# A change to a kernel

A Trainium2 kernel in Tile. Each change is traced through the code before it is run; then its result is given, and at the end why.

## The inputs

From the reference program:

~~~python
D_MODEL = 2048
BATCH = 1
SEQ = 512
DEPTH = 1
DIFF_HEADS = 8
DIFF_D = 64
NSA_HEADS = 8
NSA_KV = 2
NSA_GROUP = NSA_HEADS // NSA_KV
NSA_DK = 128
NSA_DV = 128
CMP_LEN = 32
CMP_STRIDE = 16
CMP_HIDDEN = 256
SLC_LEN = 64
SLC_TOPK = 16
WINDOW = 512
N_BUCKETS = 32
MAX_DISTANCE = 128
D_FF = 5632
CONV_W = 3
Q_BLOCK = 128
EPS = 1e-6
NEG = -1e30
FORCE = 1e30
TINY = 1e-30
DIFF_QK = DIFF_HEADS * 2 * DIFF_D
DIFF_V = DIFF_HEADS * 2 * DIFF_D
NSA_Q = NSA_HEADS * NSA_DK
NSA_K = NSA_KV * NSA_DK
NSA_V = NSA_KV * NSA_DV
N_GATES = NSA_HEADS * 3
SPLIT_SIZES = (DIFF_QK, DIFF_QK, DIFF_V, NSA_Q, NSA_K, NSA_V, NSA_K, NSA_V, NSA_K, NSA_V, N_GATES)
IN_COLS = 2 * DIFF_QK + DIFF_V + NSA_Q + 3 * (NSA_K + NSA_V) + N_GATES
MIX_WIDTH = DIFF_HEADS * 2 * DIFF_D + NSA_HEADS * NSA_DV
kernel_name = 'hybrid_diffattn_nsa_convglu_block'
_drawn_inputs = setup_inputs
def setup_inputs(seed: int = 0) -> dict:
    key = jax.random.key(seed)
    ks = jax.random.split(key, 24)
    f32 = jnp.float32
    def nrm(k, shape, scale):
        return jax.random.normal(k, shape, f32) * scale
    def gain(k, shape):
        return 1.0 + 0.05 * jax.random.normal(k, shape, f32)
    return {
        'x': nrm(ks[0], (BATCH, SEQ, D_MODEL), 1.0),
        'pre_mix_norm': gain(ks[1], (DEPTH, D_MODEL)),
        'w_in': nrm(ks[2], (DEPTH, D_MODEL, IN_COLS), D_MODEL ** -0.5),
        'lambda_q1': nrm(ks[3], (DEPTH, DIFF_D), 0.1),
        'lambda_k1': nrm(ks[4], (DEPTH, DIFF_D), 0.1),
        'lambda_q2': nrm(ks[5], (DEPTH, DIFF_D), 0.1),
        'lambda_k2': nrm(ks[6], (DEPTH, DIFF_D), 0.1),
        'diff_subln': gain(ks[7], (DEPTH, 2 * DIFF_D)),
        'cmp_pos_k': nrm(ks[8], (DEPTH, CMP_LEN, NSA_DK), 0.1),
        'cmp_pos_v': nrm(ks[9], (DEPTH, CMP_LEN, NSA_DV), 0.1),
        'cmp_k_w1': nrm(ks[10], (DEPTH, CMP_LEN * NSA_DK, CMP_HIDDEN), (CMP_LEN * NSA_DK) ** -0.5),
        'cmp_k_w2': nrm(ks[11], (DEPTH, CMP_HIDDEN, NSA_DK), CMP_HIDDEN ** -0.5),
        'cmp_v_w1': nrm(ks[12], (DEPTH, CMP_LEN * NSA_DV, CMP_HIDDEN), (CMP_LEN * NSA_DV) ** -0.5),
        'cmp_v_w2': nrm(ks[13], (DEPTH, CMP_HIDDEN, NSA_DV), CMP_HIDDEN ** -0.5),
        'rel_bias': nrm(ks[14], (N_BUCKETS, DIFF_HEADS + NSA_HEADS), 0.5),
        'w_out': nrm(ks[15], (DEPTH, MIX_WIDTH, D_MODEL), MIX_WIDTH ** -0.5),
        'post_mix_norm': gain(ks[16], (DEPTH, D_MODEL)),
        'pre_ffn_norm': gain(ks[17], (DEPTH, D_MODEL)),
        'w_up': nrm(ks[18], (DEPTH, D_MODEL, 2 * D_FF), D_MODEL ** -0.5),
        'conv_w': nrm(ks[19], (DEPTH, CONV_W, 2 * D_FF), CONV_W ** -0.5),
        'conv_b': nrm(ks[20], (DEPTH, 2 * D_FF), 0.01),
        'w_down': nrm(ks[21], (DEPTH, D_FF, D_MODEL), D_FF ** -0.5),
        'post_ffn_norm': gain(ks[22], (DEPTH, D_MODEL)),
    }
def setup_inputs(seed=0):
    import zlib
    import numpy as np
    out = dict(_drawn_inputs(seed))
    spreads = {}
    factors = {'lambda_q2': 8.0, 'cmp_pos_k': 8.0, 'conv_b': 6.92}
    for name, (base, spread) in spreads.items():
        noise = np.random.default_rng([zlib.crc32(name.encode()), seed]).standard_normal(out[name].shape)
        drawn = base * np.exp(spread * noise) if base else spread * noise
        out[name] = __import__('jax').numpy.asarray(drawn.astype(out[name].dtype))
    for name, factor in factors.items():
        out[name] = (out[name] * factor).astype(out[name].dtype)
    return out
~~~

## The kernel

This version passes the check below.

~~~python
import math
from collections import deque
from contextlib import ExitStack
import numpy as np
import concourse.bass as bass
import concourse.tile as tile
import concourse.bacc as bacc
from concourse import mybir
from concourse.bass_utils import run_bass_kernel_spmd
from concourse.masks import make_identity
F = mybir.dt.float32
R = mybir.dt.float32r
AF = mybir.ActivationFunctionType
OP = mybir.AluOpType
AX = mybir.AxisListType
D = 2048
S = 512
KC = D // 128
NT = S // 128
DH = 8
NH = 8
NKV = 2
DFF = 5632
NJ = DFF // 128
NBLK = 31
EPS = 1e-6
TINY = 1e-30
NEG = -1e30
NB = 32
RW = 640
GROUP = 4
LAM_INIT = 0.8 - 0.6 * math.exp(-0.3 * 0)
GC = math.sqrt(2.0 / math.pi)
V_GPRE = 0
V_SUB = 16
V_POSK = 17
V_POSV = 49
V_CW = 81
V_CB = V_CW + 3 * 88
V_N = V_CB + 88
NSLOT = 38
PARK = 14
LAG = 3
def body(ctx, tc, xT, x, vecs, lam4, tab, onehot, cmpm, wst, wdv, wvs, wvg, w1, w2, wo, wu, wd,
         gpost, gffn, gpff, out):
    nc = tc.nc
    cp = ctx.enter_context(tc.tile_pool(name="consts", bufs=1))
    wp = ctx.enter_context(tc.tile_pool(name="weights", bufs=1))
    sp = ctx.enter_context(tc.tile_pool(name="slots", bufs=1))
    st = ctx.enter_context(tc.tile_pool(name="stats", bufs=1))
    pp = ctx.enter_context(tc.tile_pool(name="psum", bufs=1, space=bass.MemoryType.PSUM))
    dp = ctx.enter_context(tc.tile_pool(name="dram", bufs=1, space=bass.MemoryType.DRAM))
    ctx.enter_context(tc.manual_schedule())
    V, A, P, T = nc.vector, nc.scalar, nc.gpsimd, nc.tensor
    def slot(dt=F):
        return sp.tile([128, 512], dt, name="s", tag="s", bufs=NSLOT)
    def bank():
        return pp.tile([128, 512], F, name="b", tag="b", bufs=8)
    def stat(n=4):
        return st.tile([128, 16], F, name="st", tag="st", bufs=24)[:, :n]
    def mm(o, a, b, start, stop):
        T.matmul(o, a, b, start=start, stop=stop, skip_group_check=True)
    H = cp.tile([128, 2, KC, 512], R, name="H")
    ident = cp.tile([128, 128], F, name="ident")
    vec = cp.tile([128, V_N], F, name="vec")
    half = cp.tile([128, 4], F, name="half")
    gates = cp.tile([128, NT, 24], F, name="gates")
    rstd = cp.tile([128, NT], F, name="rstd")
    rstd_b = cp.tile([128, 512], F, name="rstd_b")
    neglam = cp.tile([128, 1], F, name="neglam")
    sub8 = cp.tile([128, 1], F, name="sub8")
    cmk = cp.tile([128, 2, 128], F, name="cmk")
    w2h = cp.tile([128, 2, 2, 128], R, name="w2h")
    w2l = cp.tile([128, 2, 2, 128], R, name="w2l")
    kch = cp.tile([128, NKV, 32], R, name="kch")
    kcl = cp.tile([128, NKV, 32], R, name="kcl")
    vch = cp.tile([32, NKV, 128], R, name="vch")
    vcl = cp.tile([32, NKV, 128], R, name="vcl")
    rv = dp.tile([16, RW], F, name="rv")
    rows_b = dp.tile([16, 128, RW], F, name="rows_b")
    park = dp.tile([PARK, 128, 512], F, name="park")
    xpark = dp.tile([S, D], F, name="xpark")
    pending = deque()
    flying = []
    pace = {"rate": 2.0, "credit": 0.0, "now": 0}
    def step():
        now = pace["now"] = pace["now"] + 1
        if now % 2:
            run = [f for f in flying if f[1] >= 2 and now - f[2] >= (LAG if f[1] == 2 else 1)]
        else:
            run = [f for f in flying if f[1] == 1]
            if pending:
                run.insert(0, [pending.popleft(), 0, now])
                flying.append(run[0])
        for f in run:
            f[0][f[1]]()
            f[1] += 1
            f[2] = now
        flying[:] = [f for f in flying if f[1] < len(f[0])]
    def tick():
        pace["credit"] += pace["rate"]
        while pace["credit"] >= 1.0:
            pace["credit"] -= 1.0
            step()
    def flush():
        while pending or flying:
            step()
    def nothing():
        pass
    def split(hi, lo, src):
        A.activation(hi, src, AF.Copy)
        V.tensor_tensor(lo, src, hi.bitcast(F), OP.subtract)
    def rms(ss, n, width):
        V.tensor_scalar(ss, ss, 1.0 / width, EPS, op0=OP.mult, op1=OP.add)
        P.tensor_tensor(ss, ss, half[:, :n], OP.pow)
    units = []
    def unit(src, n, mms, prep=None, after=None, start=None):
        units.append(dict(src=src, n=n, mms=mms, prep=prep, after=after, start=start))
    def stationary(srcs, evac, start=None):
        box = {}
        nh = len(srcs)
        per = KC // nh
        for k, src in enumerate(srcs):
            def mms(hi, lo, k=k):
                if k == 0:
                    box["b"] = bank()
                b = box["b"]
                for c in range(per):
                    cc = k * per + c
                    h = hi[:, c * 128:(c + 1) * 128]
                    mm(b, h, H[:, 0, cc], cc == 0, False)
                    mm(b, h, H[:, 1, cc], False, False)
                    mm(b, lo[:, c * 128:(c + 1) * 128], H[:, 0, cc], False, cc == KC - 1)
                    if c % 2:
                        yield
            unit(src, per * 128, mms, start=start if k == 0 else None,
                 after=(lambda: evac(box["b"])) if k == nh - 1 else None)
    def moving(srcs, width, nch, evac, prep=None, start=None, before=None):
        box = {}
        c0 = 0
        for k, (src, n) in enumerate(zip(srcs, nch)):
            def mms(hi, lo, c0=c0, n=n, k=k):
                if k == 0:
                    box["b"] = [bank() for _ in range(NT)]
                h3 = hi[:, :n * width].rearrange("p (c w) -> p c w", w=width)
                l3 = lo[:, :n * width].rearrange("p (c w) -> p c w", w=width)
                for c in range(n):
                    cc = c0 + c
                    if before:
                        before(cc)
                    for t in range(NT):
                        b = box["b"][t][:, :width]
                        ts = slice(t * 128, (t + 1) * 128)
                        mm(b, H[:, 0, cc, ts], h3[:, c], cc == 0, False)
                        mm(b, H[:, 0, cc, ts], l3[:, c], False, False)
                        mm(b, H[:, 1, cc, ts], h3[:, c], False, cc == KC - 1)
                        if t % 2:
                            yield
            last = k == len(srcs) - 1
            unit(src, n * width, mms, prep=(lambda part, c0=c0: prep(c0, part)) if prep else None,
                 start=start if k == 0 else None, after=(lambda: evac(box["b"])) if last else None)
            c0 += n
    xraw = {}
    def load_x(c0, n):
        for c in range(c0, c0 + n):
            xraw[c] = slot()
            nc.sync.dma_start(xraw[c], xT[c])
    def split_x(c0, n):
        for c in range(c0, c0 + n):
            g = vec[:, V_GPRE + c:V_GPRE + c + 1]
            A.activation(H[:, 0, c], xraw[c], AF.Copy, scale=g)
            V.scalar_tensor_tensor(H[:, 1, c], xraw[c], g, H[:, 0, c].bitcast(F), op0=OP.mult, op1=OP.subtract)
            del xraw[c]
    xsum = st.tile([128, NT, 4], F, name="xsum")
    def x_square(t, q):
        box = {}
        def get():
            box["x"] = slot()
            nc.sync.dma_start(box["x"], x[t * 128:(t + 1) * 128, q * 512:(q + 1) * 512])
        def square():
            A.activation(box["x"], box["x"], AF.Square, accum_out=xsum[:, t, q:q + 1])
        return [get, nothing, nothing, nothing, square]
    def x_rstd():
        V.tensor_reduce(rstd, xsum, axis=AX.X, op=OP.add)
        rms(rstd, 4, D)
    def x_bcast():
        b = bank()
        for t in range(NT):
            T.transpose(b[:, t * 128:(t + 1) * 128], rstd[:, t:t + 1].to_broadcast([128, 128]), ident)
        A.activation(rstd_b, b, AF.Copy)
    def tables():
        tb = st.tile([33, 16], F, name="tb")
        oh = sp.tile([33, RW], F, name="oh", tag="pt", bufs=4)
        nc.gpsimd.dma_start(tb[:NB], tab)
        V.memset(tb[NB:NB + 1], NEG)
        nc.gpsimd.dma_start(oh, onehot)
        l4 = st.tile([128, 4, 64], F, name="l4")
        nc.gpsimd.dma_start(l4, bass.AP(tensor=lam4.tensor, offset=lam4.offset, ap=[[0, 128], [64, 4], [1, 64]]))
        nc.gpsimd.dma_start(cmk, cmpm)
        w2r = sp.tile([128, 2, 2, 128], F, name="s", tag="s", bufs=NSLOT)
        nc.gpsimd.dma_start(w2r, w2)
        def bias():
            r = sp.tile([16, RW], F, name="r", tag="pt", bufs=4)
            for o, n in ((0, 512), (512, RW - 512)):
                b = bank()
                T.matmul(b[:16, :n], tb, oh[:, o:o + n], start=True, stop=True)
                V.tensor_copy(r[:, o:o + n], b[:16, :n])
            nc.gpsimd.dma_start(rv, r)
            nc.gpsimd.dma_start(rows_b, bass.AP(tensor=rv.tensor, offset=rv.offset,
                                                ap=[[RW, 16], [0, 128], [1, RW]]))
        def lam():
            pr = st.tile([128, 2, 64], F, name="pr")
            V.tensor_tensor(pr, l4[:, 0:4:2], l4[:, 1:4:2], OP.mult)
            ls = stat(2)
            V.tensor_reduce(ls, pr, axis=AX.X, op=OP.add)
            A.activation(ls, ls, AF.Exp)
            V.tensor_tensor(neglam, ls[:, 1:2], ls[:, 0:1], OP.subtract)
            V.tensor_scalar(neglam, neglam, LAM_INIT, None, op0=OP.subtract)
            V.tensor_scalar(sub8, vec[:, V_SUB:V_SUB + 1], 1.0 - LAM_INIT, None, op0=OP.mult)
            split(w2h, w2l, w2r)
            z = st.tile([128, NKV], F, name="zero")
            V.memset(z, 0.0)
            V.tensor_copy(kch[:, :, 31], z)
            V.tensor_copy(kcl[:, :, 31], z)
        return [bias, lam]
    def evac_dmajor(scale, hi, lo):
        def f(b):
            t = slot()
            V.scalar_tensor_tensor(t, b, scale, rstd_b, op0=OP.mult, op1=OP.mult)
            split(hi, lo, t)
        return f
    def evac_tok(dst):
        def f(banks, c0=0, n=512):
            for t in range(NT):
                r = rstd[:, t:t + 1]
                hi, lo = dst[t]
                A.activation(hi, banks[t][:, :n], AF.Copy, scale=r)
                V.scalar_tensor_tensor(lo, banks[t][:, :n], r, hi.bitcast(F), op0=OP.mult, op1=OP.subtract)
        return f
    OFF = [0, 128, 384, 768]
    bias_tiles = {}
    def load_bias(h):
        bt = sp.tile([128, 512], F, name="bt", tag="s", bufs=NSLOT)
        nc.gpsimd.dma_start(bt, bass.AP(tensor=rows_b.tensor, offset=rows_b.offset + h * 128 * RW + 127,
                                        ap=[[RW - 1, 128], [1, 512]]))
        bias_tiles[h] = bt
    def softmax_items(maps, bt, combine, pts):
        zs, nm, sm = {}, {}, {}
        def scores(i):
            n = 128 * (i + 1)
            qs = slice(i * 128, (i + 1) * 128)
            zs[i] = []
            m = stat(2)
            s = sm[i] = stat(2)
            bs = []
            for qh, ql, kh, kl in maps:
                b = bank()
                bs.append(b)
                mm(b[:, :n], qh[:, qs], kh[:, :n], True, False)
                mm(b[:, :n], qh[:, qs], kl[:, :n], False, False)
                mm(b[:, :n], ql[:, qs], kh[:, :n], False, True)
            for j, b in enumerate(bs):
                z = slot()
                zs[i].append(z)
                V.tensor_tensor_reduce(out=z[:, :n], in0=b[:, :n], in1=bt[:, 384 - 128 * i:384 - 128 * i + n],
                                       scale=-1.0, scalar=3e38, op0=OP.add, op1=OP.min, accum_out=m[:, j:j + 1])
                A.activation(z[:, :n], z[:, :n], AF.Exp, bias=m[:, j:j + 1], scale=-1.0, accum_out=s[:, j:j + 1])
        def norm(i):
            n = 128 * (i + 1)
            s = sm[i][:, :len(maps)]
            V.tensor_scalar(s, s, TINY, None, op0=OP.max)
            V.reciprocal(s, s)
            combine(i, n, zs[i], s)
        def turn(i):
            n = 128 * (i + 1)
            o = slice(OFF[i], OFF[i] + n)
            for z, pt in zip(zs.pop(i), pts):
                b = bank()
                for j in range(i + 1):
                    T.transpose(b[:, j * 128:(j + 1) * 128], z[:, j * 128:(j + 1) * 128], ident)
                split(pt[0][:, o], pt[1][:, o], b[:, :n])
        return [[lambda i=i: scores(i), lambda i=i: norm(i), lambda i=i: turn(i)] for i in (3, 2, 1, 0)]
    def new_pt():
        return [sp.tile([128, 1408], R, name="pt", tag="pt", bufs=4) for _ in range(2)]
    def weighted(b, vh, vl, pt, first, last):
        plan = [(0, 0, 2), (0, 2, 2), (1, 1, 2), (1, 3, 1), (2, 2, 2), (3, 3, 1)]
        for n, (j, i, w) in enumerate(plan):
            o = b[:, i * 128:(i + w) * 128]
            def view(t):
                base = OFF[i] + j * 128
                if w == 1:
                    return t[:, base:base + 128]
                d = OFF[i + 1] - OFF[i]
                return t[:, base:base + 2 * d].rearrange("p (a b) -> p a b", a=2)[:, :, :128]
            f = first and n == 0
            mm(o, vh(j), view(pt[0]), f, False)
            mm(o, vh(j), view(pt[1]), False, False)
            mm(o, vl(j), view(pt[0]), False, last and n == len(plan) - 1)
    mix = {}
    def diff_head(h, q, k, v):
        pt = new_pt()
        bt = bias_tiles.pop(h)
        maps = [(q[0][m * 64:(m + 1) * 64], q[1][m * 64:(m + 1) * 64],
                 k[0][m * 64:(m + 1) * 64], k[1][m * 64:(m + 1) * 64]) for m in range(2)]
        def combine(i, n, z, r):
            V.tensor_scalar(z[1][:, :n], z[1][:, :n], r[:, 1:2], neglam, op0=OP.mult, op1=OP.mult)
            V.scalar_tensor_tensor(z[0][:, :n], z[0][:, :n], r[:, 0:1], z[1][:, :n], op0=OP.mult, op1=OP.add)
        cl = softmax_items(maps, bt, combine, [pt])
        g, e = divmod(h, 4)
        es = slice(e * 128, (e + 1) * 128)
        box = {}
        def av():
            b = bank()
            weighted(b, lambda j: v[g][j][0][:, es], lambda j: v[g][j][1][:, es], pt, True, True)
            box["o"] = slot()
            A.activation(box["o"], b, AF.Copy)
        def sub1():
            b = box["b"] = bank()
            for t in range(NT):
                T.transpose(b[:, t * 128:(t + 1) * 128], box["o"][:, t * 128:(t + 1) * 128], ident)
            ss = box["s"] = stat()
            j = slot()
            for t in range(NT):
                A.activation(j[:, :128], b[:, t * 128:(t + 1) * 128], AF.Square, accum_out=ss[:, t:t + 1])
            rms(ss, 4, 128)
        def sub2():
            o = box["o"] = slot()
            V.tensor_tensor(o.rearrange("p (a b) -> p a b", a=4), box["b"].rearrange("p (a b) -> p a b", a=4),
                            box["s"][:, :, None].to_broadcast([128, 4, 128]), OP.mult)
        def sub3():
            b = bank()
            for t in range(NT):
                T.transpose(b[:, t * 128:(t + 1) * 128], box["o"][:, t * 128:(t + 1) * 128], ident)
            m = slot()
            A.activation(m, b, AF.Copy, scale=sub8)
            nc.gpsimd.dma_start(park[h], m)
        cl[-1] += [av, sub1, sub2, sub3]
        return cl
    def nsa_head(h, q, kk, vv):
        g = h // 4
        bt = bias_tiles.pop(DH + h)
        box = {}
        def cmp1():
            b = bank()
            kh, kl = kch[:, g], kcl[:, g]
            for t in range(NT):
                qs = slice(t * 128, (t + 1) * 128)
                o = b[:, t * 32:(t + 1) * 32]
                mm(o, q[0][:, qs], kh, True, False)
                mm(o, q[0][:, qs], kl, False, False)
                mm(o, q[1][:, qs], kh, False, True)
            z = box["z"] = slot()
            z3 = z[:, :128].rearrange("p (a b) -> p a b", a=4)
            V.tensor_tensor(z[:, :128], b[:, :128], cmk[:, 0], OP.add)
            mx = stat()
            V.tensor_reduce(mx, z3, axis=AX.X, op=OP.max)
            V.tensor_tensor(z3, z3, mx[:, :, None].to_broadcast([128, 4, 32]), OP.subtract)
            A.activation(z[:, :128], z[:, :128], AF.Exp)
        def cmp2():
            z = box["z"]
            z3 = z[:, :128].rearrange("p (a b) -> p a b", a=4)
            V.tensor_tensor(z[:, :128], z[:, :128], cmk[:, 1], OP.mult)
            s = stat()
            V.tensor_reduce(s, z3, axis=AX.X, op=OP.add)
            V.tensor_scalar(s, s, TINY, None, op0=OP.max)
            V.reciprocal(s, s)
            V.tensor_tensor(s, s, gates[:, :, h * 3], OP.mult)
            V.tensor_tensor(z3, z3, s[:, :, None].to_broadcast([128, 4, 32]), OP.mult)
        def cmp3():
            b = bank()
            for t in range(NT):
                T.transpose(b[:32, t * 128:(t + 1) * 128], box["z"][:, t * 32:(t + 1) * 32], ident)
            pc = box["pc"] = [slot(R), slot(R)]
            A.activation(pc[0][:31], b[:31], AF.Copy)
            V.tensor_tensor(pc[1][:31], b[:31], pc[0][:31].bitcast(F), OP.subtract)
        def cmp4():
            b = box["b"] = bank()
            pc = box["pc"]
            mm(b, vch[:31, g], pc[0][:31], True, False)
            mm(b, vch[:31, g], pc[1][:31], False, False)
            mm(b, vcl[:31, g], pc[0][:31], False, False)
        pts = [new_pt(), new_pt()]
        def combine(i, n, z, r):
            for br in range(2):
                V.tensor_scalar(z[br][:, :n], z[br][:, :n], r[:, br:br + 1],
                                gates[:, i, h * 3 + 1 + br:h * 3 + 2 + br], op0=OP.mult, op1=OP.mult)
        def av(br):
            es = slice((br * 2 + g) * 128, (br * 2 + g + 1) * 128)
            weighted(box["b"], lambda j: vv[j][0][:, es], lambda j: vv[j][1][:, es], pts[br], False, br == 1)
        maps = [(q[0], q[1]) + tuple(kk[br][g]) for br in range(2)]
        cl = [[cmp1, cmp2, cmp3, cmp4]] + softmax_items(maps, bt, combine, pts)
        def done():
            mix[h] = slot()
            A.activation(mix[h], box["b"], AF.Copy)
            if DH + h < PARK:
                nc.gpsimd.dma_start(park[DH + h], mix.pop(h))
        cl[-1] += [lambda: av(0), lambda: (av(1), done())]
        return cl
    make_identity(nc, ident)
    V.memset(half, -0.5)
    nc.scalar.dma_start(vec, vecs)
    bgl = tables()
    vd = [[[None, None] for _ in range(NT)] for _ in range(2)]
    hold = {}
    def start_bg0():
        pace["rate"] = 2.0
        pending.extend([nothing] for _ in range(3))
        for t in range(NT):
            for q in range(4):
                pending.append(x_square(t, q))
        pending.extend([nothing] for _ in range(4))
        pending.append([x_rstd, nothing, x_bcast])
        pending.extend([f] for f in bgl)
    for g in range(2):
        def evac(banks, g=g):
            if g == 0:
                flush()
            for t in range(NT):
                vd[g][t] = [slot(R), slot(R)]
            evac_tok(vd[g])(banks)
        moving([wdv[g * 8 + k] for k in range(8)], 512, [2] * 8, evac,
               prep=(lambda c0, part: split_x(c0 + part, 1)) if g == 0 else None,
               start=start_bg0 if g == 0 else None)
    def st_src(u):
        return [wst[2 * u], wst[2 * u + 1]]
    for h in range(DH):
        k = {}
        def evac_k(b, h=h):
            hold["k", h] = [slot(R), slot(R)]
            evac_dmajor(1.0, *hold["k", h])(b)
            load_bias(h)
        def evac_q(b, h=h):
            hold["q", h] = [slot(R), slot(R)]
            evac_dmajor(0.125, *hold["q", h])(b)
            pace["rate"] = 0.7
            pending.extend(diff_head(h, hold.pop(("q", h)), hold.pop(("k", h)), vd))
        stationary(st_src(2 * h), evac_k)
        stationary(st_src(2 * h + 1), evac_q)
    kvT = {}
    for u in range(4):
        def evac(b, u=u):
            t = kvT[u] = slot()
            V.tensor_tensor(t, b, rstd_b, OP.mult)
        stationary(st_src(16 + u), evac)
    n0 = len(units)
    kk = [[None, None], [None, None]]
    vv = [None] * NT
    for u in range(4):
        g, br = divmod(u, 2)
        def evac(b, g=g, br=br):
            kk[br][g] = [slot(R), slot(R)]
            evac_dmajor(1.0, *kk[br][g])(b)
        stationary(st_src(20 + u), evac)
    def evac_vs(banks):
        for t in range(NT):
            vv[t] = [slot(R), slot(R)]
        evac_tok([[a[:, :256], b[:, :256]] for a, b in vv])(banks, n=256)
    moving([wvs[k] for k in range(4)], 256, [4] * 4, evac_vs)
    def evac_vg(banks):
        evac_tok([[a[:, 256:], b[:, 256:]] for a, b in vv])(banks, n=256)
        hr = stat()
        V.tensor_scalar(hr, rstd, 0.5, None, op0=OP.mult)
        for t in range(NT):
            A.activation(gates[:, t], banks[t][:, 256:280], AF.Tanh, scale=hr[:, t:t + 1])
        V.tensor_scalar(gates, gates, 0.5, 0.5, op0=OP.mult, op1=OP.add)
    nch = [3, 3, 3, 3, 2, 2]
    offs = np.cumsum([0] + nch)
    moving([wvg[:, offs[k]:offs[k + 1]].rearrange("p c w -> p (c w)") for k in range(6)], 280, nch, evac_vg)
    projA = units[n0:]
    del units[n0:]
    cbox = {}
    for kv in range(2):
        for u in range(8):
            def prep(part, kv=kv, u=u):
                if part:
                    return
                bl = cbox["blk"] = slot()
                b4 = bl[:, :248].rearrange("p (l g c) -> p l g c", l=4, g=2)
                l0 = 4 * u
                pos = vec[:, (V_POSK, V_POSV)[kv] + l0:][:, :4]
                for g in range(NKV):
                    k3 = kvT[kv * 2 + g].rearrange("p (c r) -> p c r", r=16)
                    o = l0 // 16
                    v3 = k3[:, o:o + 31, l0 % 16:l0 % 16 + 4].rearrange("p c r -> p r c")
                    V.tensor_tensor(b4[:, :, g], v3, pos[:, :, None].to_broadcast([128, 4, 31]), OP.add)
                bs = cbox["bs", kv, u] = [slot(R), slot(R)]
                split(bs[0][:, :248], bs[1][:, :248], bl[:, :248])
            def mms(hi, lo, kv=kv, u=u):
                if u == 0:
                    cbox["b"] = bank()
                b = cbox["b"][:62, :256]
                bh, bl = cbox.pop(("bs", kv, u))
                for l in range(4):
                    c = slice(l * 62, (l + 1) * 62)
                    w = slice(l * 256, (l + 1) * 256)
                    mm(b, bh[:, c], hi[:, w], u == 0 and l == 0, False)
                    mm(b, bh[:, c], lo[:, w], False, False)
                    mm(b, bl[:, c], hi[:, w], False, u == 7 and l == 3)
                yield
            def after(kv=kv):
                b = cbox["b"][:62, :256]
                t = {}
                def g1():
                    h = t["h"] = slot()[:62, :256]
                    s = t["s"] = slot()[:62, :256]
                    A.activation(h, b, AF.Copy)
                    A.activation(s, h, AF.Square)
                    V.tensor_scalar(s, s, 0.044715, 1.0, op0=OP.mult, op1=OP.add)
                    V.tensor_tensor(s, s, h, OP.mult)
                    A.activation(s, s, AF.Tanh, scale=GC)
                def g2():
                    h, s = t["h"], t["s"]
                    V.scalar_tensor_tensor(h, s, 1.0, h, op0=OP.add, op1=OP.mult)
                    V.tensor_scalar(h, h, 0.5, None, op0=OP.mult)
                def g3():
                    b2 = bank()
                    for j in range(2):
                        T.transpose(b2[:, j * 64:j * 64 + 62], t["h"][:, j * 128:(j + 1) * 128], ident[:62, :62])
                    hs = t["hs"] = [slot(R), slot(R)]
                    for j in range(2):
                        o = slice(j * 62, (j + 1) * 62)
                        split(hs[0][:, o], hs[1][:, o], b2[:, j * 64:j * 64 + 62])
                def g4():
                    hh, hl = t["hs"]
                    b3 = bank()
                    if kv == 0:
                        for j in range(2):
                            o = slice(j * 62, (j + 1) * 62)
                            mm(b3[:, :62], w2h[:, 0, j], hh[:, o], j == 0, False)
                            mm(b3[:, :62], w2h[:, 0, j], hl[:, o], False, False)
                            mm(b3[:, :62], w2l[:, 0, j], hh[:, o], False, j == 1)
                        for g in range(NKV):
                            split(kch[:, g, :31], kcl[:, g, :31], b3[:, g * 31:(g + 1) * 31])
                    else:
                        for g in range(NKV):
                            r = b3[:31, g * 128:(g + 1) * 128]
                            for j in range(2):
                                o = slice(j * 62 + g * 31, j * 62 + (g + 1) * 31)
                                mm(r, hh[:, o], w2h[:, 1, j], j == 0, False)
                                mm(r, hh[:, o], w2l[:, 1, j], False, False)
                                mm(r, hl[:, o], w2h[:, 1, j], False, j == 1)
                            split(vch[:31, g], vcl[:31, g], r)
                pending.append([g1, g2, g3, g4])
            unit(w1[kv * 8 + u], 1024, mms, prep=prep, after=after if u == 7 else None)
    projB = units[n0:]
    del units[n0:]
    while projA or projB:
        if projA:
            units.append(projA.pop(0))
        if projB:
            units.append(projB.pop(0))
    for h in range(NH):
        def evac(b, h=h):
            if h == 0:
                flush()
            q = [slot(R), slot(R)]
            load_bias(DH + h)
            evac_dmajor(128.0 ** -0.5, *q)(b)
            pace["rate"] = 1.3
            pending.extend(nsa_head(h, q, kk, vv))
        stationary(st_src(24 + h), evac)
    msum = st.tile([128, NT, 4], F, name="msum")
    x2sum = st.tile([128, NT, 4], F, name="x2sum")
    mg = {}
    rows = {}
    def row(src):
        r = [slot() for _ in range(4)]
        for q in range(4):
            nc.gpsimd.dma_start(r[q], bass.AP(tensor=src.tensor, offset=src.offset + q * 512, ap=[[0, 128], [1, 512]]))
        return r
    parked = {}
    def start_out():
        pace["rate"] = 2.0
        for c in range(PARK):
            parked[c] = slot()
            nc.gpsimd.dma_start(parked[c], park[c])
    def need_mix(c):
        if c in parked:
            split(H[:, 0, c], H[:, 1, c], parked.pop(c))
        elif mix:
            flush()
            for h in sorted(mix):
                split(H[:, 0, DH + h], H[:, 1, DH + h], mix[h])
            mix.clear()
            rows["post"] = row(gpost)
    def second_norm(toks):
        def tokstages(t):
            box = {}
            def load():
                box["x"] = [slot() for _ in range(4)]
                for q in range(4):
                    nc.gpsimd.dma_start(box["x"][q], x[t * 128:(t + 1) * 128, q * 512:(q + 1) * 512])
            def r1():
                r = box["r"] = stat(1)
                V.tensor_reduce(r, msum[:, t], axis=AX.X, op=OP.add)
                rms(r, 1, D)
            def x2(q):
                V.scalar_tensor_tensor(mg[t, q], mg[t, q], box["r"], box["x"][q], op0=OP.mult, op1=OP.add)
                A.activation(box["x"][q], mg[t, q], AF.Square, accum_out=x2sum[:, t, q:q + 1])
            def r2():
                r = box["r2"] = stat(1)
                V.tensor_reduce(r, x2sum[:, t], axis=AX.X, op=OP.add)
                rms(r, 1, D)
            def h2(q):
                h = box["h", q] = box["x"][q]
                V.scalar_tensor_tensor(h, mg[t, q], box["r2"], rows["ffn"][q], op0=OP.mult, op1=OP.mult)
                nc.gpsimd.dma_start(xpark[t * 128:(t + 1) * 128, q * 512:(q + 1) * 512], mg.pop((t, q)))
            def turn(q):
                h = box.pop(("h", q))
                b = bank()
                for j in range(4):
                    T.transpose(b[:, j * 128:(j + 1) * 128], h[:, j * 128:(j + 1) * 128], ident)
                hs = H[:, 0, 4 * q:4 * q + 4, t * 128:(t + 1) * 128]
                ls = H[:, 1, 4 * q:4 * q + 4, t * 128:(t + 1) * 128]
                b3 = b.rearrange("p (a b) -> p a b", a=4)
                A.activation(hs, b3, AF.Copy)
                V.tensor_tensor(ls, b3, hs.bitcast(F), OP.subtract)
            return [load, r1] + [lambda q=q: x2(q) for q in range(4)] + [r2, nothing] + [
                lambda q=q: ((h2(q) if q < 4 else None), (turn(q - 1) if q else None)) for q in range(5)]
        for t in toks:
            pending.append(tokstages(t))
    def out_pass(toks, first):
        order = [(g, k) for g in range(4) for k in range(8)]
        if first:
            order = [(g, k) for g in range(2) for k in range(6)] + [(g, k) for g in range(2) for k in (6, 7)] + order[16:]
        box = {}
        for n, (g, k) in enumerate(order):
            def mms(hi, lo, g=g, k=k):
                if k == 0:
                    box[g] = [bank() for _ in toks]
                for c in range(2):
                    cc = 2 * k + c
                    if first and g == 0:
                        need_mix(cc)
                    w = slice(c * 512, (c + 1) * 512)
                    for b, t in zip(box[g], toks):
                        ts = slice(t * 128, (t + 1) * 128)
                        mm(b, H[:, 0, cc, ts], hi[:, w], cc == 0, False)
                        mm(b, H[:, 0, cc, ts], lo[:, w], False, False)
                        mm(b, H[:, 1, cc, ts], hi[:, w], False, cc == KC - 1)
                    yield
            def after(g=g, last=n == 31):
                for b, t in zip(box.pop(g), toks):
                    j = slot()
                    A.activation(j, b, AF.Square, accum_out=msum[:, t, g:g + 1])
                    mg[t, g] = slot()
                    V.tensor_tensor(mg[t, g], b, rows["post"][g], OP.mult)
                if last:
                    if first:
                        rows["ffn"] = row(gffn)
                    second_norm(toks)
            def begin(n=n):
                if first and n == 0:
                    start_out()
            unit(wo[g * 8 + k], 1024, mms, after=after if k == 7 else None, start=begin)
    out_pass((0, 1), True)
    out_pass((2, 3), False)
    conv = {}
    gact = {}
    y = {}
    ysum = st.tile([128, NT, 4], F, name="ysum")
    def up_items(j, which, b):
        ch = which * NJ + j
        def taps():
            c = conv[j, which] = slot()
            w = [vec[:, V_CW + k * 88 + ch:V_CW + k * 88 + ch + 1] for k in range(3)]
            A.activation(c, b, AF.Identity, scale=w[2], bias=vec[:, V_CB + ch:V_CB + ch + 1])
            V.scalar_tensor_tensor(c[:, 1:], b[:, :511], w[1], c[:, 1:], op0=OP.mult, op1=OP.add)
            V.scalar_tensor_tensor(c[:, 2:], b[:, :510], w[0], c[:, 2:], op0=OP.mult, op1=OP.add)
        def poly():
            c = conv[j, 0]
            s = conv[j, 2] = slot()
            A.activation(s, c, AF.Square)
            V.tensor_scalar(s, s, 0.044715, 1.0, op0=OP.mult, op1=OP.add)
            V.tensor_tensor(s, s, c, OP.mult)
        def tanh():
            s = conv[j, 2]
            A.activation(s, s, AF.Tanh, scale=GC)
        def gate():
            c = conv[j, 0]
            V.scalar_tensor_tensor(c, conv.pop((j, 2)), 1.0, c, op0=OP.add, op1=OP.mult)
        def prod():
            c = conv.pop((j, 1))
            V.scalar_tensor_tensor(c, conv.pop((j, 0)), 0.5, c, op0=OP.mult, op1=OP.mult)
            gact[j] = [slot(R), slot(R)]
            split(gact[j][0], gact[j][1], c)
        return [taps, poly, tanh, gate] if which == 0 else [taps, nothing, nothing, prod]
    def up_evac(j, which):
        def f(b):
            pending.append(up_items(j, which, b))
        return f
    def down_mms(b, hi, lo, G, k, t, first, last):
        ts = slice(t * 128, (t + 1) * 128)
        for c in range(2):
            gh, gl = gact[G * GROUP + 2 * k + c]
            w = slice(c * 512, (c + 1) * 512)
            mm(b, gh[:, ts], hi[:, w], first and c == 0, False)
            mm(b, gh[:, ts], lo[:, w], False, False)
            mm(b, gl[:, ts], hi[:, w], False, last and c == 1)
    def accumulate(t, g, b, G):
        if G == 0:
            y[t, g] = slot()
            V.tensor_copy(y[t, g], b)
        else:
            V.tensor_tensor(y[t, g], y[t, g], b, OP.add)
    NP = GROUP // 2
    def down(G):
        for g in range(4):
            box = {}
            for k in range(NP):
                def mms(hi, lo, g=g, k=k, box=box):
                    if k == 0:
                        box["b"] = [bank() for _ in range(NT)]
                    for t in range(NT):
                        down_mms(box["b"][t], hi, lo, G, k, t, k == 0, k == NP - 1)
                        yield
                        if k == NP - 1:
                            accumulate(t, g, box["b"][t], G)
                unit(wd[(G * NP + k) * 4 + g], 1024, mms)
    NG = NJ // GROUP
    def first_pair():
        held = {}
        def part(which, k, cols, hi, lo):
            b = held[which]
            for c in range(8):
                cc = k * 8 + c
                h = hi[:, c * 128:(c + 1) * 128]
                mm(b[:, cols], h, H[:, 0, cc, cols], cc == 0, False)
                mm(b[:, cols], h, H[:, 1, cc, cols], False, False)
                mm(b[:, cols], lo[:, c * 128:(c + 1) * 128], H[:, 0, cc, cols], False, cc == KC - 1)
                if c % 2:
                    yield
        order = [(0, 0), (1, 0), (0, 1), (1, 1)]
        for n, (which, k) in enumerate(order):
            def mms(hi, lo, which=which, k=k):
                if k == 0:
                    held[which] = bank()
                held[which, k] = hi, lo
                yield from part(which, k, slice(0, 256), hi, lo)
            def start():
                pace["rate"] = 2.0
            def after():
                flush()
                for which, k in ((0, 0), (1, 0), (0, 1), (1, 1)):
                    for _ in part(which, k, slice(256, 512), *held.pop((which, k))):
                        pass
                up_evac(0, 0)(held[0])
                up_evac(0, 1)(held[1])
                rows.clear()
            unit(wu[which * 2 + k], 1024, mms, start=start if n == 0 else None, after=after if n == 3 else None)
            if which == 1:
                units[-1]["tag"] = "pt"
            units[-1]["late"] = n == 3
    for G in range(NG):
        for j in range(G * GROUP, (G + 1) * GROUP):
            if j == 0:
                first_pair()
            else:
                for which in range(2):
                    stationary([wu[(j * 2 + which) * 2 + k] for k in range(2)], up_evac(j, which))
            if G and j == G * GROUP:
                down(G - 1)
    raws, his = {}, {}
    def fetch(i):
        u = units[i]
        r = raws[i] = wp.tile([128, 1024], F, name="raw", tag="raw", bufs=3)
        if i == 0:
            for c in range(2):
                load_x(c, 1)
                nc.sync.dma_start(r[:, c * 512:(c + 1) * 512], u["src"][:, c * 512:(c + 1) * 512])
            return
        if i < 8:
            load_x(2 * i, 2)
        nc.sync.dma_start(r[:, :u["n"]], u["src"])
    def prepare(i, part):
        u = units[i]
        n = u["n"]
        if u["prep"]:
            u["prep"](part)
        if part == 0:
            if u.get("tag"):
                his[i] = [sp.tile([128, 1408], R, name="pt", tag="pt", bufs=4)[:, :1024] for _ in range(2)]
            else:
                his[i] = (wp.tile([128, 1024], R, name="hi", tag="hi", bufs=2),
                          wp.tile([128, 1024], R, name="lo", tag="lo", bufs=2))
        hi, lo = his[i]
        o = slice(part * 512, min(n, part * 512 + 512))
        split(hi[:, o], lo[:, o], raws[i][:, o])
        if part == 1:
            del raws[i]
    N = len(units)
    for i in range(min(2, N)):
        fetch(i)
    prepare(0, 0)
    prepare(0, 1)
    for i in range(N):
        if i + 2 < N:
            fetch(i + 2)
        u = units[i]
        if u["start"]:
            u["start"]()
        hi, lo = his.pop(i)
        todo = [0, 1] if i + 1 < N else []
        for _ in u["mms"](hi, lo):
            if todo and not u.get("late"):
                prepare(i + 1, todo.pop(0))
            tick()
        if u["after"] and u.get("late"):
            u["after"]()
        while todo:
            prepare(i + 1, todo.pop(0))
        if u["after"] and not u.get("late"):
            u["after"]()
    G = NG - 1
    def hold_down(k, g):
        m = k * 4 + g
        r = wp.tile([128, 1024], F, name="raw", tag="raw", bufs=3)
        nc.sync.dma_start(r, wd[(G * NP + k) * 4 + g])
        for c in range(2):
            split(H[:, 0, 2 * m + c], H[:, 1, 2 * m + c], r[:, c * 512:(c + 1) * 512])
    gp = row(gpff)
    for g in range(4):
        hold_down(0, g)
    flush()
    for g in range(4):
        hold_down(1, g)
    for t in range(NT):
        x2 = [slot() for _ in range(4)]
        for q in range(4):
            nc.gpsimd.dma_start(x2[q], xpark[t * 128:(t + 1) * 128, q * 512:(q + 1) * 512])
        bs = [bank() for _ in range(4)]
        for k in range(NP):
            for g in range(4):
                m = 2 * (k * 4 + g)
                hi = H[:, 0, m:m + 2].rearrange("p a b -> p (a b)")
                lo = H[:, 1, m:m + 2].rearrange("p a b -> p (a b)")
                down_mms(bs[g], hi, lo, G, k, t, k == 0, k == NP - 1)
        for g in range(4):
            accumulate(t, g, bs[g], G)
            j = slot()
            A.activation(j, y[t, g], AF.Square, accum_out=ysum[:, t, g:g + 1])
        r = stat(1)
        V.tensor_reduce(r, ysum[:, t], axis=AX.X, op=OP.add)
        rms(r, 1, D)
        for q in range(4):
            V.scalar_tensor_tensor(y[t, q], y[t, q], r, gp[q], op0=OP.mult, op1=OP.mult)
            V.tensor_tensor(y[t, q], y[t, q], x2[q], OP.add)
            nc.sync.dma_start(out[t * 128:(t + 1) * 128, q * 512:(q + 1) * 512], y[t, q])
def _buckets():
    n = np.arange(S)
    nf = np.maximum(n, 1).astype(np.float32)
    large = 16 + (np.log(nf / np.float32(16)) / np.float32(math.log(8)) * np.float32(16)).astype(np.int32)
    return np.where(n < 16, n, np.minimum(large, NB - 1))
def _onehot():
    oh = np.zeros((NB + 1, RW), np.float32)
    b = _buckets()
    for j in range(RW):
        d = 511 - j
        oh[b[d] if d >= 0 else NB, j] = 1.0
    return oh
def _cmp_masks():
    q = np.arange(S)[:, None]
    c = np.arange(32)[None, :]
    ok = (16 * c + 31 <= q) & (c < NBLK)
    m = np.stack([np.where(ok, 0.0, NEG), np.where(ok, 1.0, 0.0)]).astype(np.float32)
    return np.ascontiguousarray(m.reshape(2, NT, 128, 32).transpose(2, 0, 1, 3).reshape(128, 2, 128))
def _halves(w, k=8):
    n = w.shape[1] // 128
    return w.reshape(2, 8, 128, n, 128).transpose(3, 0, 2, 1, 4).reshape(n * 2, 128, 1024)
def _layout(i):
    f = lambda n: np.asarray(i[n])[0]
    x = f("x")
    w = f("w_in")
    blk = lambda o, n: w[:, o:o + n]
    order = []
    for h in range(DH):
        order += [blk(1024 + 128 * h, 128), blk(128 * h, 128)]
    order += [blk(4096 + 128 * k, 128) for k in range(4)]
    for g in range(NKV):
        order += [blk(4608 + 128 * g, 128), blk(5120 + 128 * g, 128)]
    order += [blk(3072 + 128 * h, 128) for h in range(NH)]
    col = lambda v: v.reshape(-1, 128).T
    dv = blk(2048, 1024).reshape(8, 2, 128, 2, 512).transpose(3, 0, 2, 1, 4).reshape(16, 128, 1024)
    vs = blk(4864, 256).reshape(4, 4, 128, 256).transpose(0, 2, 1, 3).reshape(4, 128, 1024)
    vg = blk(5376, 280).reshape(16, 128, 280).transpose(1, 0, 2)
    w1 = np.concatenate([f(n).reshape(8, 4, 128, 256).transpose(0, 2, 1, 3).reshape(8, 128, 1024)
                         for n in ("cmp_k_w1", "cmp_v_w1")])
    w2 = np.stack([f(n).reshape(2, 128, 128).transpose(1, 0, 2) for n in ("cmp_k_w2", "cmp_v_w2")], axis=1)
    wo = f("w_out").reshape(8, 2, 128, 4, 512).transpose(3, 0, 2, 1, 4).reshape(32, 128, 1024)
    wu = f("w_up").reshape(2, 8, 128, 2, NJ, 128).transpose(4, 3, 0, 2, 1, 5).reshape(NJ * 4, 128, 1024)
    wd = f("w_down").reshape(NJ // 2, 2, 128, 4, 512).transpose(0, 3, 2, 1, 4).reshape(NJ * 2, 128, 1024)
    vecs = np.concatenate([col(f("pre_mix_norm")), col(f("diff_subln")), f("cmp_pos_k").T, f("cmp_pos_v").T,
                           f("conv_w").reshape(3, 88, 128).transpose(2, 0, 1).reshape(128, 264),
                           col(f("conv_b"))], axis=1)
    lam4 = np.stack([f("lambda_q1"), f("lambda_k1"), f("lambda_q2"), f("lambda_k2")])
    arrays = dict(xT=x.T.reshape(KC, 128, S), x=x, vecs=vecs, lam4=lam4, tab=np.asarray(i["rel_bias"]),
                  onehot=_onehot(), cmpm=_cmp_masks(), wst=_halves(np.concatenate(order, axis=1)),
                  wdv=dv, wvs=vs, wvg=vg, w1=w1, w2=w2, wo=wo, wu=wu, wd=wd,
                  gpost=f("post_mix_norm"), gffn=f("pre_ffn_norm"), gpff=f("post_ffn_norm"))
    return {k: np.ascontiguousarray(v) for k, v in arrays.items()}
def kernel(**inputs):
    arrays = _layout(inputs)
    nc = bacc.Bacc("TRN2", target_bir_lowering=False, num_devices=1)
    aps = {k: nc.dram_tensor(k, v.shape, mybir.dt.from_np(v.dtype), kind="ExternalInput").ap()
           for k, v in arrays.items()}
    out = nc.dram_tensor("out", (S, D), F, kind="ExternalOutput").ap()
    with tile.TileContext(nc) as tc:
        with ExitStack() as ctx:
            body(ctx, tc, out=out, **aps)
    r = run_bass_kernel_spmd(nc, [arrays], core_ids=[0])
    return np.asarray(r.results[0]["out"]).reshape(1, S, D)
~~~

## The check

Each version is built for the chip and then run in the instruction-level simulator with its race detector on. The run must end, and the outputs must be finite and agree with the reference within bounds. A version can fail by a data race, a semaphore race, a deadlock, NaN or inf, wrong values, a read of memory that it has not written, or a refusal by the build. The simulator fills memory that was never written with NaN and refuses most reads of bytes that still belong to an earlier tile. Tile gives a tile its slot at its first write; tiles of one tag take their slots in the order in which the code first writes them, while other ready work may be reordered; a deadlock over slots is found when the kernel is built.

## Change 1, to the kernel above

~~~diff
--- before.py
+++ after.py
@@ -115,7 +115,7 @@
         P.tensor_tensor(ss, ss, half[:, :n], OP.pow)
     units = []
     def unit(src, n, mms, prep=None, after=None, start=None):
-        units.append(dict(src=src, n=n, mms=mms, prep=prep, after=after, start=start))
+        units.append(dict(src=src, n=n, mms=mms, prep=prep, after=after, start=start, late=False, defer=False, tag=None))
     def stationary(srcs, evac, start=None):
         box = {}
         nh = len(srcs)
@@ -135,6 +135,7 @@
                         yield
             unit(src, per * 128, mms, start=start if k == 0 else None,
                  after=(lambda: evac(box["b"])) if k == nh - 1 else None)
+            units[-1]["defer"] = True
     def moving(srcs, width, nch, evac, prep=None, start=None, before=None):
         box = {}
         c0 = 0
@@ -556,7 +557,7 @@
             q = [slot(R), slot(R)]
             load_bias(DH + h)
             evac_dmajor(128.0 ** -0.5, *q)(b)
-            pace["rate"] = 1.3
+            pace["rate"] = 1.2
             pending.extend(nsa_head(h, q, kk, vv))
         stationary(st_src(24 + h), evac)
     msum = st.tile([128, NT, 4], F, name="msum")
@@ -570,7 +571,7 @@
         return r
     parked = {}
     def start_out():
-        pace["rate"] = 2.0
+        pace["rate"] = 0.8
         for c in range(PARK):
             parked[c] = slot()
             nc.gpsimd.dma_start(parked[c], park[c])
@@ -622,7 +623,7 @@
     def out_pass(toks, first):
         order = [(g, k) for g in range(4) for k in range(8)]
         if first:
-            order = [(g, k) for g in range(2) for k in range(6)] + [(g, k) for g in range(2) for k in (6, 7)] + order[16:]
+            order = [(g, k) for k in range(8) for g in range(2)] + order[16:]
         box = {}
         for n, (g, k) in enumerate(order):
             def mms(hi, lo, g=g, k=k):
@@ -646,6 +647,7 @@
                     mg[t, g] = slot()
                     V.tensor_tensor(mg[t, g], b, rows["post"][g], OP.mult)
                 if last:
+                    pace["rate"] = 1.0
                     if first:
                         rows["ffn"] = row(gffn)
                     second_norm(toks)
@@ -778,7 +780,7 @@
         if u["prep"]:
             u["prep"](part)
         if part == 0:
-            if u.get("tag"):
+            if u["tag"]:
                 his[i] = [sp.tile([128, 1408], R, name="pt", tag="pt", bufs=4)[:, :1024] for _ in range(2)]
             else:
                 his[i] = (wp.tile([128, 1024], R, name="hi", tag="hi", bufs=2),
@@ -793,6 +795,7 @@
         fetch(i)
     prepare(0, 0)
     prepare(0, 1)
+    deferred = []
     for i in range(N):
         if i + 2 < N:
             fetch(i + 2)
@@ -801,16 +804,27 @@
             u["start"]()
         hi, lo = his.pop(i)
         todo = [0, 1] if i + 1 < N else []
+        def ahead():
+            if todo:
+                prepare(i + 1, todo.pop(0))
+            if not todo:
+                while deferred:
+                    deferred.pop(0)()
         for _ in u["mms"](hi, lo):
-            if todo and not u.get("late"):
-                prepare(i + 1, todo.pop(0))
+            if not u["late"]:
+                ahead()
             tick()
-        if u["after"] and u.get("late"):
+        if u["late"]:
             u["after"]()
-        while todo:
-            prepare(i + 1, todo.pop(0))
-        if u["after"] and not u.get("late"):
-            u["after"]()
+        while todo or deferred:
+            ahead()
+        if u["after"] and not u["late"]:
+            if u["defer"]:
+                deferred.append(u["after"])
+            else:
+                u["after"]()
+    while deferred:
+        deferred.pop(0)()
     G = NG - 1
     def hold_down(k, g):
         m = k * 4 + g
~~~

### Trace

1. The hunks in order.
 - `unit(...)` gains `late=False, defer=False, tag=None`: dictionary keys only.
 - `stationary` sets `units[-1]["defer"] = True` on each of its units. Its evacuation reads one bank of tag "b".
 - The NSA `evac` sets rate 1.2 where it was 1.3: pace of `nsa_head` chains, tags "s", "pt" and "b".
 - `start_out` sets rate 0.8 where it was 2.0. It loads 14 slots from `park`.
 - The first `out_pass` order interleaves g 0 and g 1 over k = 0..7: two pairs of banks.
 - `after` of the last out unit sets rate 1.0.
 - `prepare` reads `u["tag"]`.
 - The main loop gains `deferred` and `ahead`, and a drain after the loop.

2. Keys. Each unit is made by `unit`, and `first_pair` overwrites "tag" and "late" afterwards, so `u["tag"]` and `u["late"]` always exist. The late unit comes from `unit(wu..., after=after if n == 3)`, so its `u["after"]()` is callable. Closed.

3. When does a deferred evacuation run? `ahead` first does `prepare(i + 1, 0)`. On the second yield it does part 1, finds `todo` empty and runs `deferred`, then `tick()` follows. With a unit of 4 yields the evacuation therefore runs before tick 2 of the next unit. A w1 unit yields once, and there `while todo or deferred: ahead()` finishes the work. The bank stays live about one tick longer, among eight. `ahead` reads `todo` and `i` in the same trip that defined it. Closed.

4. Does a prepare need something that a deferred evacuation produces? The last kvT unit (u = 3) defers into the first projA unit, which prepares projB unit 0 before the drain. That `prep` has kv = 0 and reads `kvT[kv * 2 + g]`, that is kvT[0] and kvT[1], both written earlier. kvT[3] is first read at kv = 1, many units later. Closed by that index.

5. The up projections. The evacuation of j = 4G-1 runs in the first unit of j = 4G. Four units of four ticks at rate 2.0 give about 28 steps after it, and `prod` comes about 7 steps after its pop, so `gact` exists when `down(G - 1)` indexes it. The last pair drains before `hold_down` and `flush()`. Closed.

6. The out order. Bank pairs box[0] and box[1] both stay open over k = 0..7, four banks in all. They were also open together in the old order. Group (0,k) precedes (1,k), so `need_mix(cc)` under `g == 0` still writes H before g = 1 reads it. `rows["post"]` is set at cc = 14, before the first `after` at (0,7). Closed, provided that `parked` holds the right data.

7. So who writes `park[c]` before `start_out` reads it? `start_out` issues `nc.gpsimd.dma_start(parked[c], park[c])` for c = 0..13. Rows 8..13 come from `done()` of NSA heads 0..5, through `nc.gpsimd.dma_start(park[DH + h], mix.pop(h))`. `done` is the last item of a head's last chain, so its place depends on the pace.

8. Ticks. Each NSA head has two units, with `if c % 2: yield` and per = 8, so 4 + 4 = 8 ticks. Number the ticks from the first q unit. Head 0's evacuation now runs before tick 10. It flushes everything, then sets rate 1.2. `start_out` is the `start` of the first out unit, run after tick 64 and before that unit's loop. Ticks 10 to 64 are 55 ticks. 55 x 1.2 = 66 steps, and the carried credit is under 1.0, so at most 66 steps (start below 67).

9. Pops. Each head gives 5 chains: `[cmp1, cmp2, cmp3, cmp4]` and four softmax chains. `step` pops one chain on even `now` only, so one every two steps. Heads 0..5 give 30 chains. The queue does not run dry: a head brings 5 chains every 8 ticks, which is 9.6 steps or 4.8 pops. Counted from head 0's evacuation, pop 30 falls at step 59 if the first step is even, otherwise 60.

10. Run the last chain of head 5, popped at p: `scores` at p and `norm` at p+2, the next even step. `turn` needs `now - f[2] >= LAG` with LAG = 3 on an odd step, so p+5. `av(0)` is at p+7, and `(av(1), done())` at p+9. So `done` of head 5 is at step 68 or 69, while `start_out` stands after step 66.

11. Is the margin real for both parities? Step 59 + 9 = 68 and 60 + 9 = 69, both above 66. A lower credit or an idle step only makes `done` later. Head 4: pop 25 at 49 or 50, `done` at 58 or 59, in time. So exactly `park[13]` is read early.

12. Cross-check against the earlier numbers. Head 5 was queued after tick 48, and 16 ticks at 1.3 gave about 20.8 steps before `start_out`. With 5.2 pops per head there was no growing backlog, so five pops in about 10 steps plus 9 fitted. Moving the evacuation and dropping to 1.2 removes that margin.

13. What follows in the machine? Dependencies come from the traced order. `parked[13] <- park[13]` is traced before any write of park row 13, so it has no producer to wait on. The later write from `done` is ordered behind it as a write after a read. The DMA loads DRAM bytes never written, which the simulator holds as NaN. `need_mix(13)` would then split them into H[:, :, 13], and the products would carry NaN.

14. Does anything refill `parked[13]`? `done` for h = 5 has DH + h = 13 < PARK, so it pops the tile out of `mix` into `park`, and nothing reads it again. At cc = 14, `mix` is used only for heads 6 and 7. Nothing repairs it.

15. Slots around `start_out`: vv 8, kk of g = 1 4, parked 14, head 6 q and bias 3, z and pc about 6. After head 7's evacuation the count touches 38 to 39. A waiting first write on ScalarE can be released by TensorE's `cmp4` or `turn`, which do not depend on it. A build deadlock is possible but not shown. Head 7's evacuation also resets the rate from 0.8 to 1.2: pace only.

16. Weighing. The early read of `park[13]` is certain for either parity and any credit. The slot pressure is only possible. Forecast: the run meets a read of never-written DRAM first, with NaN as its consequence if it were let through.

Verdict before the run: it reads memory that it has not written, or goes out of bounds (chance of passing: 5 in 100).

### Result

The version produced NaN or inf.

~~~text
NonfiniteError: park_92 has 65536 nan elements, 100%
~~~

## Trying a fix

Steps 7 to 12 already found this fault: `start_out` loads `park[13]` before `done` of NSA head 5 has stored it. The message's 65536 elements are one 128 x 512 row of `park`, all NaN, matching one early row. A repair can trace that load after its store.

~~~diff
--- before.py
+++ after.py
@@ -571,9 +571,11 @@
         return r
     parked = {}
+    def load_parked(c):
+        parked[c] = slot()
+        nc.gpsimd.dma_start(parked[c], park[c])
     def start_out():
         pace["rate"] = 0.8
-        for c in range(PARK):
-            parked[c] = slot()
-            nc.gpsimd.dma_start(parked[c], park[c])
+        for c in range(DH):
+            load_parked(c)
     def need_mix(c):
         if c in parked:
@@ -655,4 +657,6 @@
                 if first and n == 0:
                     start_out()
+                if first and n < PARK - DH:
+                    load_parked(DH + n)
             unit(wo[g * 8 + k], 1024, mms, after=after if k == 7 else None, start=begin)
     out_pass((0, 1), True)
~~~

Row 13 is now loaded at the start of out unit 5, ten ticks after `start_out`, at about step 77, while head 5 stores it by step 69. It is needed only in unit 12. Every row 8 to 13 is in `parked` before its `need_mix`. At most about nine parked tiles live instead of fourteen, so slot pressure falls. Paces and bank order stay as they were. What remains is a later fault that the NaN hid. Chance of passing: 88 in 100.

The patched version passed the check.

The patch cures the fault: the load of row 13 is traced after its store, and the run confirms finite values within bounds, though not on a chip. Rates, deferral and the new order stay; five loads, of rows 9 to 13, are issued later, while row 8 is still loaded right after `start_out`. The pass does not show the forecast's tile count. Row 13 still relies on a count, about step 77 against 69, so a pace slow enough to use up that gap would need a guard on `done`.

## Why change 1 failed

Of the writes to the bytes that it reads, a DMA load waits only for those traced before it. That follows from step 13's traced-order rule, and the NaN bears it out.

Before the change the pace alone protected rows 8 to 13 of `for c in range(PARK)`. Head 5 was queued after tick 48, its chains needed at most 19 steps, and 16 ticks at 1.3 gave at least 20. Even with the deferral, 55 ticks at 1.3 would give at least 71 steps, so the line `pace["rate"] = 1.2` is decisive.

A chip would be harmed too (not run): head 5's output goes to `park[13]` after its only read, so H gets whatever that DRAM held.

The trace in hindsight. The forecast named the right read and its NaN. The verdict's kind was off: the result is listed as NaN or inf, not as a read of memory that it has not written. Steps 8 to 11 decided it, and their counts hold.

One number is off. Step 5 says "about 28 steps after it"; the evacuation runs before the second of 16 ticks, so 15 ticks at 2.0 give 30, and its conclusion stands.

Step 15's "38 to 39" slots is an estimate, not a count. The result settles that doubt for this version, since a program was built and ran as far as the read. The patched version also built and passed, so no slot deadlock was found there. Step 13's NaN fill is confirmed by the message.

To carry over. When a change alters the pace or deferral of queued work, count steps from the queueing point to every later fixed read of what that work stores, here `start_out` against head 5's `done`. A load traced before its store has no producer to wait for.
